# A change to a kernel

A Trainium2 kernel in raw Bass. Each change is traced through the code before it is run; then its result is given, and at the end why.

## The inputs

From the reference program:

~~~python
D_MODEL = 1024
BATCH = 1
SEQ = 256
DEPTH = 1
PLE_DIM = 256
EPS = 1e-6
GDN_HEADS = 8
GDN_DK = 128
GDN_DV = 128
GDN_CONV = 4
GDN_CHUNK = 64
GDN_QK = GDN_HEADS * GDN_DK
GDN_V = GDN_HEADS * GDN_DV
FOX_HEADS = 16
FOX_HD = 64
FOX_W = FOX_HEADS * FOX_HD
FOX_QBLOCK = 128
N_EXPERTS = 64
TOP_K = 8
D_EXPERT = 256
D_SHARED = 256
ROUTED_SCALE = 2.5
MOE_TOKEN_BLOCK = 128
IN_SPLITS = (2 * GDN_QK + GDN_V, GDN_V, GDN_HEADS, GDN_HEADS, 3 * FOX_W, FOX_HEADS, 2 * D_MODEL)
D_IN = 2 * GDN_QK + 2 * GDN_V + 2 * GDN_HEADS + 3 * FOX_W + FOX_HEADS + 2 * D_MODEL
kernel_name = 'hybrid_gdn_fox_moe_block'
_drawn_inputs = setup_inputs
def setup_inputs(seed: int = 0) -> dict:
    key = jax.random.key(seed)
    ks = jax.random.split(key, 32)
    f32 = jnp.float32
    L = DEPTH
    def nrm(k, shape, fan_in):
        return jax.random.normal(k, shape, f32) * (fan_in ** -0.5)
    def gain(k, shape):
        return 1.0 + 0.05 * jax.random.normal(k, shape, f32)
    dt = jnp.exp(jax.random.uniform(ks[5], (L, GDN_HEADS), f32, math.log(1e-3), math.log(0.1)))
    return {
        'x': jax.random.normal(ks[0], (BATCH, SEQ, D_MODEL), f32),
        'p': jax.random.normal(ks[1], (DEPTH, BATCH, SEQ, PLE_DIM), f32),
        'norm_mix': gain(ks[2], (L, D_MODEL)),
        'w_in': nrm(ks[3], (L, D_MODEL, D_IN), D_MODEL),
        'conv_w': nrm(ks[4], (L, GDN_CONV, 2 * GDN_QK + GDN_V), GDN_CONV),
        'a_log': jnp.log(jax.random.uniform(ks[6], (L, GDN_HEADS), f32, 1.0, 16.0)),
        'dt_bias': dt + jnp.log(-jnp.expm1(-dt)),
        'gdn_norm': gain(ks[7], (L, GDN_DV)),
        'fox_f_bias': 3.0 + 0.5 * jax.random.normal(ks[8], (L, FOX_HEADS), f32),
        'q_norm': gain(ks[9], (L, FOX_HD)),
        'k_norm': gain(ks[10], (L, FOX_HD)),
        'w_branch_gdn': nrm(ks[11], (L, GDN_V, D_MODEL), GDN_V),
        'w_branch_fox': nrm(ks[12], (L, FOX_W, D_MODEL), FOX_W),
        'w_out': nrm(ks[13], (L, D_MODEL, D_MODEL), D_MODEL),
        'norm_ffn': gain(ks[14], (L, D_MODEL)),
        'w_router': nrm(ks[15], (L, D_MODEL, N_EXPERTS), D_MODEL),
        'router_bias': 0.01 * jax.random.normal(ks[16], (L, N_EXPERTS), f32),
        'we_gate': nrm(ks[17], (L, N_EXPERTS, D_MODEL, D_EXPERT), D_MODEL),
        'we_up': nrm(ks[18], (L, N_EXPERTS, D_MODEL, D_EXPERT), D_MODEL),
        'we_down': nrm(ks[19], (L, N_EXPERTS, D_EXPERT, D_MODEL), D_EXPERT),
        'ws_gate': nrm(ks[20], (L, D_MODEL, D_SHARED), D_MODEL),
        'ws_up': nrm(ks[21], (L, D_MODEL, D_SHARED), D_MODEL),
        'ws_down': nrm(ks[22], (L, D_SHARED, D_MODEL), D_SHARED),
        'w_ple': nrm(ks[23], (L, PLE_DIM, D_MODEL), PLE_DIM),
        'ple_norm': gain(ks[24], (L, D_MODEL)),
        'ple_gate_norm': gain(ks[25], (L, D_MODEL)),
        'w_ple_gate': nrm(ks[26], (L, D_MODEL, D_MODEL), D_MODEL),
    }
def setup_inputs(seed=0):
    import zlib
    import numpy as np
    out = dict(_drawn_inputs(seed))
    spreads = {}
    factors = {'ple_norm': 3.012, 'ple_gate_norm': 7.603}
    for name, (base, spread) in spreads.items():
        noise = np.random.default_rng([zlib.crc32(name.encode()), seed]).standard_normal(out[name].shape)
        drawn = base * np.exp(spread * noise) if base else spread * noise
        out[name] = jnp.asarray(drawn.astype(out[name].dtype))
    for name, factor in factors.items():
        out[name] = (out[name] * factor).astype(out[name].dtype)
    return out
~~~

## The kernel

This version passes the check below. Parts that the changes do not touch are left out, as marked.

~~~python
from contextlib import ExitStack
import concourse.bass as bass
from concourse import mybir
P = 128
F32 = mybir.dt.float32
BF16 = mybir.dt.bfloat16
ALU = mybir.AluOpType
ACT = mybir.ActivationFunctionType
AX = mybir.AxisListType
S, D = 256, 1024
NT = S // P
KC = D // P
GH, DK = 8, 128
FH, FD = 16, 64
NE, TOPK, DE = 64, 8, 256
ROUTED_SCALE = 2.5
EPS = 1e-6
BLK = 32
# ... lines 19 to 21 left out
WT = 512
A_SLOTS = 3
CAP = 32
PAIRS = NE // 2
EW = KC * DE
PAIR_WORDS = 6 * EW
LOOKAHEAD = 4
SLOTS = 3
TURNS = tuple(len(range(i, PAIRS, SLOTS)) for i in range(SLOTS))
# ... lines 31 to 38 left out
TQ_BESIDE = {4 + i: f"tq.{n}.{j}" for i, (j, n) in enumerate(TQ_ORDER)}
# ... lines 40 to 45 left out
HC = KC // 2
LO, HI = slice(0, HC), slice(HC, KC)
# ... lines 48 to 93 left out
def placed(fills):
    opened, turn, at = [0] * 8, {}, {}
    for name, banks in fills:
        i = turn.get(banks, 0)
        turn[banks] = i + 1
# ... lines 99 to 102 left out
def program(nc, x, p, norm_mix, w_in, conv_w, a_log, dt_bias, gdn_norm, fox_f_bias, q_norm, k_norm,
            w_branch_gdn, w_branch_fox, w_out, norm_ffn, w_router, router_bias, we_gate, we_up, we_down,
            ws_gate, ws_up, ws_down, w_ple, ple_norm, ple_gate_norm, w_ple_gate, out):
    ctx = ExitStack()
    with ctx:
        def sb(name, shape, dt=F32):
            return ctx.enter_context(nc.sbuf_tensor(name, shape, dt))
        def sem(name):
            return ctx.enter_context(nc.semaphore(name))
        bank = [ctx.enter_context(nc.psum_tensor(f"bank{i}", [P, 512], F32)) for i in range(8)]
        h = sb("h", [P, NT, D])
        actT = sb("actT", [P, KC, S])
# ... lines 115 to 123 left out
        rbias = sb("rbias", [P, NE])
        NX = NE + LOOKAHEAD
        posx = sb("posx", [P, NT, NX])
        gparts = sb("gparts", [P, NT, NX, 3], BF16)
        iota = sb("iota", [P, CAP])
        onehot = sb("onehot", [P, NT * 2 * CAP], BF16)
# ... lines 130 to 132 left out
        pick = sb("pick", [48, 16], BF16)
        gb3 = sb("gb3", [P, 2, 3, 16], BF16)
        cf3 = sb("cf3", [P, NT, 3, 16], BF16)
        passes = sb("passes", [P, 3], mybir.dt.int32)
        gslot = sb("gslot", [P, 1])
        wsm = sb("wsm", [P, KC, 32])
        wrt = sb("wrt", [P, KC, NE])
        stat_used = [0]
        stat = sb("stat", [P, 1000])
        def stats(n):
            lo = stat_used[0]
            stat_used[0] += n
            assert stat_used[0] <= 1000
            return stat[:, lo:lo + n]
        A_WORDS = 45056
        arena = sb("arena", [P, A_WORDS])
        def at(lo, n):
            assert lo + n <= A_WORDS
            return arena[:, lo:lo + n]
        wring = [at(i * KC * WT, KC * WT).rearrange("p (c n) -> p c n", c=KC) for i in range(A_SLOTS)]
        R1 = A_SLOTS * KC * WT
# ... lines 154 to 156 left out
        def prob(lo, n=16):
            return at(lo, n * P).rearrange("p (b t) -> p b t", b=n)
# ... lines 159 to 180 left out
        oT = at(R2 + 4096, 2048).rearrange("p (c t) -> p c t", c=KC)
# ... lines 182 to 186 left out
        ofT = at(TX, 2048).rearrange("p (c t) -> p c t", c=KC)
        mix = at(R1 + 4096, 2048).rearrange("p (n c) -> p n c", n=NT)
        mixf = at(TDT, 2048).rearrange("p (n c) -> p n c", n=NT)
        mixT = at(36864, 2048).rearrange("p (c t) -> p c t", c=KC)
        pair_at = [24576, 12288, 0]
        ering = [at(lo, PAIR_WORDS) for lo in pair_at]
        gu_in = [r[:, 0:4 * EW].rearrange("p (m e w) -> p m e w", m=2, e=2) for r in ering]
        d_in = [r[:, 4 * EW:6 * EW].rearrange("p (e w) -> p e w", e=2) for r in ering]
        D0, D1, D2 = (lo + 4 * EW for lo in pair_at)
# ... lines 196 to 199 left out
        xg = at(B0 + 5120, D).rearrange("p (c s) -> p c s", c=KC)
# ... lines 201 to 204 left out
        hid, sil = at(B0 + 7168, 256), at(B0 + 7424, 256)
        hidT = at(B0 + 7680, 256).rearrange("p (c t) -> p c t", c=2)
        spare = actT[:, :, :].rearrange("p c t -> p (c t)")
        spread = [spare[:, P // 2 * i:P // 2 * (i + 1)].bitcast(BF16) for i in range(SLOTS)]
        spread_last = spare[:, 256:256 + P]
# ... lines 210 to 212 left out
        sgw = at(D1, EW).rearrange("p (c f) -> p c f", c=KC)
        suw = at(D0 + EW, EW).rearrange("p (c f) -> p c f", c=KC)
# ... lines 215 to 218 left out
        wpg = [at(pair_at[2] + i * KC * WT, KC * WT).rearrange("p (c n) -> p c n", c=KC) for i in range(2)]
        gt = at(D2, 2048).rearrange("p (n c) -> p n c", n=NT)
        GC = KC // 2
        GBLOCKS = ((0, 0, 0, WT), (0, 1, WT, D), (1, 1, WT, D), (1, 0, 0, S), (1, 0, S, WT))
        gb00, gb10 = wpg[0][:, 0:GC, :], wpg[0][:, GC:KC, :]
        gb01, gb11 = wpg[1][:, 0:GC, :], wpg[1][:, GC:KC, :]
# ... lines 225 to 228 left out
        def quarters(lo):
            return [at(lo + HC * P * i, HC * P).rearrange("p (c t) -> p c t", c=HC) for i in range(4)]
        left = [actT, oT, ofT, mixT]
        tok = [quarters(lo) for lo in (R1 + 4096, RZ, R1, 0)]
        wdif = [at(lo, HC * WT).rearrange("p (c n) -> p c n", c=HC) for lo in (R1, R1, TV, TPB, R1 + 2048, 2048)]
        holes = (RF + 1536, RF + 3840)
        m1 = [at(lo, WT) for lo in (R1 + 2048, R1 + 3072, holes[0], holes[0], R2 + 4096, TDT)]
        m5 = [at(lo, WT) for lo in (R1 + 2560, R1 + 3584, holes[1], holes[1], R2 + 4608, TDT + WT)]
# ... lines 237 to 264 left out
        oss, orinv, o_normed = sem("oss"), sem("orinv"), sem("o_normed")
        fss, frinv, f_normed = sem("fss"), sem("frinv"), sem("f_normed")
        smax, sexp, sdiv = sem("smax"), sem("sexp"), sem("sdiv")
        mixed = sem("mixed")
        h_ready = sem("h_ready")
        sig_ready = sem("sig_ready")
        gates_ready = sem("gates_ready")
        p_loaded, plen_loaded = sem("p_loaded"), sem("plen_loaded")
# ... lines 273 to 279 stand in the diff
        first_parts, parts_ready, gparts_ready = sem("first_parts"), sem("parts_ready"), sem("gparts_ready")
        passes_ready = sem("passes_ready")
        onehot_ready = sem("onehot_ready")
        xa_filled, xb_filled = sem("xa_filled"), sem("xb_filled")
        xa_ready, xb_ready = sem("xa_ready"), sem("xb_ready")
        place_filled, place_ready = sem("place_filled"), sem("place_ready")
        pgu_filled, psilu, phid_ready = sem("pgu_filled"), sem("psilu"), sem("phid_ready")
        phidT_filled, phidT_ready = sem("phidT_filled"), sem("phidT_ready")
        y_filled = [sem("y0_filled"), sem("y1_filled")]
        y_ready = [sem("y0_ready"), sem("y1_ready")]
        y_high, y_rest, y_mid, y_split = (sem(q) for q in ("y_high", "y_rest", "y_mid", "y_split"))
        last_spread = sem("last_spread")
        spread_made, place_half, iota_moved, gate_mask = (sem(q) for q in ("spread_made", "place_half", "iota_moved", "gate_mask"))
        added = sem("added")
# ... lines 294 to 306 left out
        def wait_filled(eng, name):
            b, turn = place[name]
            eng.wait_ge(filled[b], turn + 1)
        def wait_drained(eng, name):
            b, turn = place[name]
            eng.wait_ge(drained[b], turn + 1)
# ... lines 313 to 328 left out
        def result(p, n, j):
            dst, lo = ((zs, 0), (merge, 0), (merge, D), (mix, 0), (mixf, 0))[p]
            return dst[:, n, lo + WT * j:lo + WT * j + WT]
# ... lines 332 to 355 left out
        fold32, fold64 = sb("fold32", [P, 32]), sb("fold64", [P, NE])
# ... lines 357 to 363 left out
        sg = smallw[:, 0:NT * NE].rearrange("p (n e) -> p n e", n=NT)
        sel = smallw[:, NT * NE:2 * NT * NE].rearrange("p (n e) -> p n e", n=NT)
        gates = gbT[:, 0:NT * NE].rearrange("p (n e) -> p n e", n=NT)
        chosen = gbT[:, NT * NE:2 * NT * NE].rearrange("p (n e) -> p n e", n=NT)
# ... lines 368 to 371 left out
        def _(sp):
# ... lines 373 to 408 left out
            sp.dma_start(rbias[:, :], router_bias.to_broadcast([P, NE])).then_inc(router_loaded, 16)
# ... lines 410 to 426 left out
            for t in range(3, len(wtiles) - 1):
                if t == W_FOX + 5:
                    box_blocks()
                if t == W_PAIRED + 1:
                    unbox_inverses()
                load(t)
            for g in range(8):
                wait_drained(sp, f"pv.{g}")
# ... lines 435 to 448 stand in the diff
            sp.wait_ge(c11_made, YA_ + 1)
            load_gate_up(0, slice(0, 2))
            load(len(wtiles) - 1)
            wait_filled(sp, "yf.D")
            sp.dma_start(ngain, norm_ffn.to_broadcast([P, D])).then_inc(ngain_loaded, 16)
            for n, j in BLOCKS:
                wait_drained(sp, f"mT.{n}.{j}")
            sp.dma_start(sgw, ws_gate[0].rearrange("(q c) f -> q c f", c=KC)).then_inc(sgw_loaded, 16)
            load_gate_up(1, slice(2, 4))
            wait_filled(sp, "wo.D")
            load_gate_up(2, slice(4, 6))
# ... lines 460 to 462 left out
            sp.dma_start(suw, ws_up[0].rearrange("(q c) f -> q c f", c=KC)).then_inc(suw_loaded, 16)
            load_down(2, slice(4, 6))
            sp.wait_ge(sgw_read, 1)
            load_down(1, slice(2, 4))
# ... lines 467 to 471 left out
            load_down(0, slice(0, 2))
            with sp.Fori(0, PAIRS // SLOTS - 1) as k:
                for s in range(SLOTS):
                    load_pair(s, bass.ds(k * 6 + (6 + 2 * s), 2), k * SLOTS + (s + 1))
            for i in range(PAIRS // SLOTS * SLOTS, PAIRS):
                load_pair(i % SLOTS, slice(2 * i, 2 * i + 2), i - SLOTS + 1)
            sp.wait_ge(passes_ready, 1)
            np_sp = sp.value_load(passes[0:1, 0:1], min_val=1, max_val=P // CAP)
            with sp.If(np_sp > 1):
                with sp.Fori(1, np_sp) as r:
                    with sp.Fori(0, PAIRS // SLOTS) as k:
                        for s in range(SLOTS):
                            load_pair(s, bass.ds(k * 6 + 2 * s, 2), r * PAIRS + k * SLOTS + (s - 1))
                    for i in range(PAIRS // SLOTS * SLOTS, PAIRS):
                        load_pair(i % SLOTS, slice(2 * i, 2 * i + 2), r * PAIRS + (i - 1))
            sp.wait_ge(pgu_filled, sp.value_load(passes[0:1, 2:3], min_val=PAIRS - 2, max_val=PAIRS * (P // CAP) - 2))
            for j in range(2):
                sp.dma_start(wpg[j], w_ple_gate[0].rearrange("(c q) n -> q c n", q=P)[:, :, WT * j:WT * j + WT]).then_inc(wpg_loaded, 16)
            for i, (n, _, lo, hi) in enumerate(GBLOCKS):
                sp.wait_ge(out_ready, i + 1)
                sp.dma_start(out[0, n * P:(n + 1) * P, lo:hi], gt[:, n, lo:hi]).then_inc(out_stored, 16)
            sp.wait_ge(out_stored, 16 * len(GBLOCKS))
        @block.gpsimd
        def _(pool):
# ... lines 496 to 511 left out
            g.iota(iota[:, :], [[1, CAP]], base=0, channel_multiplier=0, allow_small_or_imprecise_dtypes=True).then_inc(consts, 1)
            og = own_gate[:, :].rearrange("p (b k) -> p b k", b=4)
            seq(select(og, ones[:, 0:12].rearrange("p (b k) -> p b k", b=4), ALU.is_ge, 0.0, 0, [[-CAP, 4], [0, 3]], 1))
            select(og, og, ALU.is_ge, 0.0, CAP - 1, [[CAP, 4], [0, 3]], -1).then_inc(gate_mask, 1)
# ... lines 516 to 526 left out
            seq(g.memset(pick[:, :], 0.0))
            for k in range(3):
                ins = select(pick[:, :], pick[:, :], ALU.not_equal, 1.0, -16 * k, [[-1, 16]], 1)
# ... lines 530 to 537 left out
            for i, (j, n) in enumerate(TQ_ORDER):
# ... lines 539 to 566 left out
        def _(act):
# ... lines 568 to 573 left out
            def squares(k, src, junk, ready=None):
                for n in range(NT):
                    if ready is None:
# ... lines 577 to 580 left out
            def drain(name, dst, func=ACT.Copy, cols_used=512, **kw):
# ... lines 582 to 589 left out
            for c in range(4):
                ins = a.activation(actT[:, 4 + c, P:S], ps("xT.1.1")[:, c * P:c * P + P], ACT.Copy, scale=dve_cols[:, c:c + 1])
# ... lines 592 to 598 left out
            def turned(i):
                j, n = TQ_ORDER[i]
                nm = f"tq.{n}.{j}"
                if n == 1 or j > 1:
                    wait_filled(act, nm)
                    a.activation(qk[:, n, WT * j:WT * j + WT], ps(nm)[:, :], ACT.Copy).then_inc(tq_copied, 1)
# ... lines 605 to 607 left out
            for c in range(12):
# ... lines 609 to 612 left out
                a.activation(v, v, ACT.Silu).then_inc(conv_done, 1)
# ... lines 614 to 623 left out
            def halves(name, dst, lo, scale):
                wait_filled(act, name)
                for q in (0, 2 * BLK):
                    rows_ = slice(q + lo, q + lo + BLK)
                    ins = a.activation(dst(rows_, q), ps(name)[rows_, :].rearrange("p (b t) -> p b t", b=2 * GH), ACT.Copy, scale=scale)
                ins.then_inc(drained[place[name][0]], 1)
            def keep(p, i):
                act.wait_ge(half_filled, 3 * p + i + 1)
                a.activation((m1, m5)[i][p], ps(f"{PAIRED[p]}.{'AC'[i]}")[:, :], ACT.Copy).then_inc(kept, 1)
# ... lines 633 to 647 left out
            for j in range(2):
                hi = slice(2 * BLK, P)
                wait_filled(act, f"P6.{j}")
                a.activation(p6[hi, GH * j:GH * j + GH, :], ps(f"P6.{j}")[hi, :].rearrange("p (b t) -> p b t", b=GH), ACT.Copy).then_inc(drained[place[f"P6.{j}"][0]], 1)
            activate(Z_, ACT.Silu, 0, 0)
            for j in range(2):
                lo = slice(0, 2 * BLK)
                wait_filled(act, f"V6.{j}")
                a.activation(vi[lo, GH * j:GH * j + GH, 2 * BLK:P], ps(f"V6.{j}")[lo, :].rearrange("p (b t) -> p b t", b=GH), ACT.Copy, scale=-1.0).then_inc(drained[place[f"V6.{j}"][0]], 1)
            activate(Z_, ACT.Silu, 0, 1)
            for j in range(2):
                hs = slice(4 * j, 4 * j + 4)
# ... lines 660 to 662 left out
            for n, j in BLOCKS[2:]:
                activate(Z_, ACT.Silu, n, j)
# ... lines 665 to 733 left out
            def first_part(n):
                act.wait_ge(xn_ready, NT + 2 * n + 2)
                a.activation(hparts[:, 0, n, :], hn[:, n, :], ACT.Copy).then_inc(first_parts, 1)
# ... lines 737 to 745 left out
            def place_rows(n):
                for j in range(2):
                    act.wait_ge(rows_opened, 2 * n + j + 1)
                    a.activation(bank[2 * n + j][:, :], h[:, n, WT * j:WT * j + WT], ACT.Copy).then_inc(h_placed, 1)
            place_rows(0)
            def shared_silu(n):
                wait_filled(act, f"sh.{n}")
                a.activation(ssil[n], ps(f"sh.{n}")[:, 0:DE], ACT.Silu).then_inc(gu_silu, 1)
            def shared_columns(n):
                act.wait_ge(hidT_filled, n + 1)
                a.activation(shidT[n], bank[6 + n][:, 0:DE].rearrange("p (c t) -> p c t", c=2), ACT.Copy).then_inc(hidT_ready, 1)
            def gathered(t):
                act.wait_ge(xa_filled, t)
                a.activation(xg[:, 0:4, :], bank[5][:, :].rearrange("p (c s) -> p c s", c=4), ACT.Copy).then_inc(xa_ready, 1)
            shared_silu(0)
            place_rows(1)
            shared_columns(0)
            shared_silu(1)
# ... lines 764 to 782 stand in the diff
                act.wait_ge(hsum_right, n + 1)
                a.activation(hn[:, n, :], hsum[:, n, :], ACT.Square, accum_out=ss_x[2][:, n:n + 1]).then_inc(sumsq, 1)
            for i, (dst, b) in enumerate(((g1, 4), (g5, 6))):
                act.wait_ge(pg_filled, (1, 3)[i])
                a.activation(dst, bank[b][:, :], ACT.Copy).then_inc(gkept, 1)
            act.wait_ge(rinv_made, 3 * NT)
            for i, (n, _, lo, hi) in enumerate(GBLOCKS):
                act.wait_ge(gjoined, (1, 3, 5, 6, 7)[i])
                a.activation(gt[:, n, lo:hi], gt[:, n, lo:hi], ACT.Sigmoid, scale=rinv_x[2][:, n:n + 1]).then_inc(sg_ready, 1)
        @block.tensor
        def _(pe):
            t = nc.tensor
            def open_bank(name):
                b, turn = place[name]
                if turn > 0:
                    pe.wait_ge(drained[b], turn)
# ... lines 799 to 801 left out
            def transposes(name, srcs, rows_in=P):
                o = open_bank(name)
                for i, v in enumerate(srcs):
# ... lines 805 to 807 left out
            def part_transposes(name, srcs):
                o = open_bank(name)[0:48, 0:P].bitcast(BF16)
                for i, v in enumerate(srcs):
                    ins = t.transpose(o[:, i * P:i * P + P], v.rearrange("p k b -> p (k b)"), identb[:, :])
                close(ins, name)
            def project(name, w, n, lhs=actT):
                o = open_bank(name)
                for c in range(KC):
                    ins = t.matmul(o[:, :], lhs[:, c, n * P:n * P + P], w[:, c, :], start=(c == 0), stop=(c == KC - 1))
# ... lines 817 to 867 left out
            def spread_rows(name):
# ... lines 869 to 873 left out
                for i in range(4):
                    ins = t.matmul(o[:, i * P:i * P + P], bc(pick[:, 4 * int(j) + i], 1, P), row, start=True, stop=True)
                close(ins, name)
            def problems(name, lhs, rhs, hs=range(4)):
                o = open_bank(name)
                for i, b in enumerate(hs):
# ... lines 880 to 906 left out
            for c2 in range(12):
# ... lines 908 to 913 left out
                for i in range(2):
                    col = (2 * c2 + i) % 4 * P
                    for c in range(KC):
# ... lines 917 to 919 left out
                        ins = t.matmul(o[:, i * S:i * S + S], w[:, c, col:col + P], actT[:, c, :], start=(c == 0), stop=(c == KC - 1))
# ... lines 921 to 934 left out
                if c2 == 2:
# ... lines 936 to 938 left out
                    for k, m in enumerate((tri, ones)):
                        for n in range(NT):
                            lo = 48 * k + 24 * n
                            ins = t.matmul(o[:, lo:lo + 24], m[:, :], la[:, n, :], start=True, stop=True)
# ... lines 943 to 1003 left out
            def two(name, terms, hs):
                o = open_bank(name)
                for i, b in enumerate(hs):
                    for k, (lhs, rhs) in enumerate(terms):
# ... lines 1008 to 1019 left out
            def key_decays(*js):
                wait_drained(pe, "cT")
                for j in js:
                    o = open_bank(f"cb.{j}")
                    for i in range(2):
                        ins = t.matmul(o[:, i * S:i * S + S], bc(pick[:, 2 * j + i], 1, P), cT3, start=True, stop=True)
# ... lines 1026 to 1053 left out
            def products(g):
                o = [open_bank(f"s.{2 * g + i}") for i in range(2)]
                for i in range(2):
                    hp = slice(FD * i, FD * i + FD)
                    t.matmul(o[i][:, 0:P], foxT[hp, g, 0:P], foxT[hp, 8 + g, 0:P], start=True, stop=True)
                for i in range(2):
                    hp = slice(FD * i, FD * i + FD)
# ... lines 1061 to 1074 left out
            for g in range(8):
# ... lines 1076 to 1092 left out
                for k, (lo, n) in enumerate(((0, 0), (P, 0), (P, 1))):
                    for i in range(2):
                        c = 2 * D + FD * (2 * g + i)
                        ins = t.matmul(o[FD * i:FD * i + FD, lo:lo + P], fox[:, n, c:c + FD], probsT[i][:, k * P:k * P + P],
# ... lines 1097 to 1142 left out
            for c in range(HC):
                for q in range(2):
                    ins = t.matmul(o[NE * q:NE * q + NE, 0:S], wrt[:, HC * q + c, :], actT[:, HC * q + c, :], start=(c == 0), stop=(c == HC - 1))
            close(ins, "routerT")
            pe.wait_ge(sgw_loaded, 16)
            def shared(n, w, lo, chunks=range(KC)):
                o = ps(f"sh.{n}")
                for c in chunks:
                    ins = t.matmul(o[:, lo:lo + DE], actT[:, c, n * P:n * P + P], w[:, c, :], start=(c == 0), stop=(c == KC - 1))
# ... lines 1152 to 1157 left out
            def shared_columns(n):
# ... lines 1159 to 1161 left out
            def shared_down(n):
                pe.wait_ge(hidT_ready, n + 1)
                for j in range(2):
                    for c in range(2):
                        ins = t.matmul(bank[2 * n + j][:, :], shidT[n][:, c, :], sdw[:, c, WT * j:WT * j + WT],
                                       start=False, stop=False, skip_group_check=True)
# ... lines 1168 to 1172 left out
            for n in range(NT):
                ins = t.matmul(o[:, NE * n:NE * n + NE], routerT[:, n * P:n * P + P], fold64[:, :], start=True, stop=True)
            close(ins, "router")
            shared(0, sgw, 0, range(2, KC))
# ... lines 1177 to 1179 left out
            pe.wait_ge(onehot_ready, 1)
            o = open_bank("rank")
            t.matmul(o[:, 0:2 * NE], stri[:, :], chosen[:, :, :], start=True, stop=True)
            close(t.matmul(o[:, 2 * NE:4 * NE], ones[:, :], chosen[:, :, :], start=True, stop=True), "rank")
            shared(1, sgw, 0, range(4, KC)).then_inc(sgw_read, 1)
            pe.wait_ge(suw_loaded, 16)
            close(shared(0, suw, DE), "sh.0")
            shared(1, suw, DE, range(0, 4))
# ... lines 1188 to 1191 left out
            shared_columns(0)
            close(shared(1, suw, DE, range(4, KC)), "sh.1")
            def gather(t_):
                pe.wait_ge(onehot_ready, t_ + 1)
                for half, s in ((0, xa_filled), (1, xb_filled)):
                    for c in range(4):
                        for n in range(NT):
                            for k in range(3):
                                ins = t.matmul(bank[5 + half][:, c * P + n * 2 * CAP:c * P + (n + 1) * 2 * CAP], hparts[:, k, n, (4 * half + c) * P:(4 * half + c + 1) * P],
                                               onehot[:, n * 2 * CAP:(n + 1) * 2 * CAP], start=(k == 0), stop=(k == 2))
                    ins.then_inc(s, 1)
            def places(e2):
                t.transpose(bank[7][:, DE:DE + CAP * 2].bitcast(BF16), onehot[:, :], identb[:, :])
                t.matmul(bank[7][:, 400:412], onehot[:, :], gparts[:, :, e2, :], start=True, stop=True).then_inc(place_filled, 1)
            def add_parts(s):
                for j in range(2):
                    for k in range(3):
                        for n in range(NT):
                            hp = slice(2 * CAP * n, 2 * CAP * n + 2 * CAP)
                            ins = t.matmul(bank[2 * n + j][:, :], spread[s][hp, :], yparts[hp, k, WT * j:WT * j + WT],
                                           start=False, stop=False, skip_group_check=True)
                ins.then_inc(added, 1)
            def add_whole():
                for j in range(2):
                    for n in range(NT):
                        hp = slice(2 * CAP * n, 2 * CAP * n + 2 * CAP)
                        ins = t.matmul(bank[2 * n + j][:, :], spread_last[hp, :], y[hp, WT * j:WT * j + WT],
                                       start=False, stop=False, skip_group_check=True)
                ins.then_inc(added, 1)
            pe.wait_ge(parts_ready, NT)
            wait_drained(pe, "rank")
            pe.wait_ge(hidT_ready, 1)
            gather(1)
            pe.wait_ge(gparts_ready, 1)
            places(slice(0, 2))
# ... lines 1227 to 1241 stand in the diff
                    columns(1)
                if prev is None:
                    pe.wait_ge(last_spread, splits + 1)
                    add_whole()
                else:
                    pe.wait_ge(y_split, splits)
                    add_parts(prev)
                pe.wait_ge(phid_ready, before + 1)
                if columns is not None:
                    pe.wait_ge(hidT_ready, 2)
# ... lines 1252 to 1288 stand in the diff
            pe.wait_ge(y_ready[1], last + 1)
            pe.wait_ge(place_ready, last + 1)
            pe.wait_ge(last_spread, np_pe + 1)
            for n in range(NT):
                hp = slice(2 * CAP * n, 2 * CAP * n + 2 * CAP)
                for j in range(2):
                    t.matmul(bank[2 * n + j][:, :], spread_last[hp, :], y[hp, WT * j:WT * j + WT],
                             start=False, stop=True, skip_group_check=True).then_inc(added, 1)
            for n in range(NT):
                pe.wait_ge(hsum_left, n + 1)
                pe.wait_ge(hsum_right, n + 1)
                for j in range(2):
                    for c in range(4):
# ... lines 1302 to 1311 left out
            gate_product(bank[5][:, :], actT[:, GC:KC, 0:P], gb10)
# ... lines 1313 to 1326 left out
            for half in range(2):
                gate_product(bank[half][:, 0:S], actT[:, GC:KC, P:S], gdif[:, :, half * S:half * S + S])
        @block.vector
        def _(dve):
# ... lines 1331 to 1357 left out
            def split(q, done):
# ... lines 1359 to 1362 left out
                v.tensor_tensor(gb3[:, q, 2, :], r2, gb3[:, q, 1, :], ALU.subtract).then_inc(done, 1)
# ... lines 1364 to 1367 left out
            for fold, k in ((fold32, 32), (fold64, NE)):
# ... lines 1369 to 1623 left out
            def gated(n, j, lo=0):
                return merge[:, n, lo + WT * j:lo + WT * j + WT]
# ... lines 1626 to 1751 left out
            def normed(n):
                dve.wait_ge(rinv_made, NT + n + 1)
                for j in range(2):
                    cs_ = slice(HC * j, HC * j + HC)
                    v.scalar_tensor_tensor(out=hn[:, n, WT * j:WT * j + WT].rearrange("p (c q) -> p c q", c=HC),
                                           in0=h[:, n, :].rearrange("p (q c) -> p c q", c=KC)[:, cs_, :], scalar=rinv_x[1][:, n:n + 1],
                                           in1=ngain.rearrange("p (q c) -> p c q", c=KC)[:, cs_, :], op0=ALU.mult, op1=ALU.mult).then_inc(xn_ready, 1)
# ... lines 1759 to 1768 left out
            ready(3, "wo.D")
            normed(1)
            embedding(0, 1)
            embedding(1, 0)
            def rest_of_parts(n):
                dve.wait_ge(first_parts, n + 1)
                dve.wait_ge(xn_ready, 3 * NT)
                for j in range(2):
# ... lines 1777 to 1782 stand in the diff
            wait_drained(dve, "e.1.1")
            for j in range(2):
                v.memset(y[:, WT * j:WT * j + WT], 0.0).then_inc(y_ready[j], 1)
            wait_drained(dve, "router")
            for n in range(NT):
                seq(v.tensor_tensor(sel[:, n, :], sg[:, n, :], rbias[:, :], ALU.add))
                seq(v.max(top[:, n, :], sel[:, n, :]))
                seq(v.match_replace(out=gates[:, n, :], in_to_replace=top[:, n, :], in_values=sel[:, n, :], imm_value=-1e30))
                ins = v.tensor_tensor(chosen[:, n, :], gates[:, n, :], sel[:, n, :], ALU.not_equal)
                if n == 1:
                    ins.then_inc(onehot_ready, 1)
                else:
                    seq(ins)
            dve.wait_ge(onehot_ready, 1)
# ... lines 1797 to 1801 left out
            def shared_hidden(n):
                dve.wait_ge(gu_silu, n + 1)
                up = ps(f"sh.{n}")[:, DE:2 * DE].rearrange("p (q c) -> p c q", c=2)
                close(v.tensor_tensor(shid[n].rearrange("p (c q) -> p c q", c=2), ssil[n].rearrange("p (q c) -> p c q", c=2), up, ALU.mult), f"sh.{n}")
            wait_filled(dve, "rank")
            px = posx[:, :, 0:NE]
            seq(v.tensor_scalar(px, ps("rank")[:, 0:2 * NE].rearrange("p (n c) -> p n c", n=NT), 1.0, None, ALU.add))
            seq(v.tensor_tensor(px, px, chosen[:, :, :], ALU.mult))
            seq(v.tensor_scalar(px, px, -1.0, None, ALU.add))
            seq(v.tensor_scalar(posx[:, :, NE:NX], posx[:, :, 0:LOOKAHEAD], -float(CAP), None, ALU.add))
            close(v.tensor_reduce(gsum[:, 0, 0:1], ps("rank")[:, 2 * NE:4 * NE], AX.X, ALU.max), "rank")
            wait_drained(dve, "rank")
            m, q = gsum[:, 0, 0:1], gsum[:, 0, 1:2]
            seq(v.tensor_scalar(q, m, float(CAP), 1.0, ALU.is_gt, ALU.add))
            for k in range(2, P // CAP):
                seq(v.scalar_tensor_tensor(out=q, in0=m, scalar=float(CAP * k), in1=q, op0=ALU.is_gt, op1=ALU.add))
            seq(v.tensor_copy(passes[:, 0:1], q))
            seq(v.tensor_scalar(passes[:, 1:2], q, float(PAIRS // 2), None, ALU.mult))
            v.tensor_scalar(passes[:, 2:3], q, float(PAIRS), -2.0, ALU.mult, ALU.add).then_inc(passes_ready, 1)
            r1 = sel[:, :, :]
            gp = lambda k: gparts[:, :, 0:NE, k]
            seq(v.tensor_copy(gp(0), gates[:, :, :]))
            seq(v.tensor_tensor(r1, gates[:, :, :], gp(0), ALU.subtract))
            seq(v.tensor_copy(gp(1), r1))
            seq(v.tensor_tensor(gp(2), r1, gp(1), ALU.subtract))
            v.tensor_copy(gparts[:, :, NE:NX, :], gparts[:, :, 0:LOOKAHEAD, :]).then_inc(gparts_ready, 1)
            dve.wait_ge(passes_ready, 1)
            def place_tokens(e2):
                dst = onehot[:, :].rearrange("p (n e s) -> p n e s", n=NT, e=2)
# ... lines 1831 to 1837 stand in the diff
                dve.wait_ge(xb_filled, t)
                v.tensor_copy(xg[:, 4:8, :], bank[6][:, :].rearrange("p (c s) -> p c s", c=4)).then_inc(xb_ready, 1)
                dve.wait_ge(place_filled, t)
                seq(v.tensor_copy(spread[s], bank[7][:, DE:DE + CAP * 2].bitcast(BF16)))
                seq(v.tensor_tensor(gpart[:, :], bank[7][:, 400:412], own_gate[:, :], ALU.mult))
                v.tensor_reduce(gslot[:, :], gpart[:, :], AX.X, ALU.add).then_inc(place_ready, 1)
            dve.wait_ge(gate_mask, 1)
# ... lines 1845 to 1856 stand in the diff
                dve.wait_ge(phid_ready, before + 1)
                v.tensor_tensor(gpart[:, :], bank[7][:, 400:412], own_gate[:, :], ALU.mult).then_inc(place_half, 1)
# ... lines 1859 to 1872 stand in the diff
                dve.wait_ge(y_high, splits + 1)
                v.tensor_tensor(y, y, yparts[:, 0, :], ALU.subtract).then_inc(y_rest, 1)
                dve.wait_ge(y_rest, splits + 1)
# ... lines 1876 to 1891 stand in the diff
            for n in range(NT):
                for j in range(2):
                    dve.wait_ge(hidT_filled, NT + 2 * n + j + 1)
                    src = bank[2 * n + j][:, :].rearrange("p (a b) -> p a b", a=4)
                    v.tensor_tensor(actT[:, 4 * j:4 * j + 4, n * P:n * P + P], src, bc(cols[:, R_NPG + 4 * j:R_NPG + 4 * j + 4], 2, P), ALU.mult).then_inc(hT_ready, 1)
            dve.wait_ge(hT_ready, 2 * NT)
            a00, a01 = actT[:, 0:GC, 0:P], actT[:, GC:KC, 0:P]
            a10, a11 = actT[:, 0:GC, P:S], actT[:, GC:KC, P:S]
            dve.wait_ge(added, np_dve * PAIRS + 4)
# ... lines 1901 to 1912 left out
            def gated_out(i):
                n, _, lo, hi = GBLOCKS[i]
                dve.wait_ge(sg_ready, i + 1)
                o = gt[:, n, lo:hi]
                seq(v.scalar_tensor_tensor(out=o, in0=e_t[:, n, lo:hi], scalar=e_ri[:, n:n + 1], in1=o, op0=ALU.mult, op1=ALU.mult))
                v.tensor_tensor(o, o, hsum[:, n, lo:hi], ALU.add).then_inc(out_ready, 1)
# ... lines 1919 to 1945 left out
_INS = ['x', 'p', 'norm_mix', 'w_in', 'conv_w', 'a_log', 'dt_bias', 'gdn_norm', 'fox_f_bias', 'q_norm', 'k_norm',
        'w_branch_gdn', 'w_branch_fox', 'w_out', 'norm_ffn', 'w_router', 'router_bias', 'we_gate', 'we_up', 'we_down',
# ... lines 1948 to 1962 left out
~~~

## The check

Each version is built for the chip and then run in the instruction-level simulator with its race detector on. The run must end, and the outputs must be finite and agree with the reference within bounds. A version can fail by a data race, a semaphore race, a deadlock, NaN or inf, wrong values, a read of memory that it has not written, or a refusal by the build. The simulator fills memory that was never written with NaN and refuses most reads of bytes that still belong to an earlier tile.

## Change 1, to the kernel above

~~~diff
--- before.py
+++ after.py
@@ -273,7 +273,8 @@
         sdw_loaded = sem("sdw_loaded")
         ess, erinv, hT_ready = sem("ess"), sem("erinv"), sem("hT_ready")
         sgw_loaded, suw_loaded, sgw_read, ngain_loaded = (sem(q) for q in ("sgw_loaded", "suw_loaded", "sgw_read", "ngain_loaded"))
-        gu_loaded = [sem(f"gu_loaded{i}") for i in range(SLOTS)]
+        gate_loaded, up_loaded = ([sem(f"{q}_loaded{i}") for i in range(SLOTS)] for q in ("gate", "up"))
+        pgate_filled = sem("pgate_filled")
         d_loaded = [sem(f"d_loaded{i}") for i in range(SLOTS)]
         gu_silu = sem("gu_silu")
         hidT_filled, hidT_ready = sem("hidT_filled"), sem("hidT_ready")
@@ -435,14 +436,20 @@
             sp.dma_start(p_t, p[0, 0].rearrange("(n q) c -> q n c", q=P)).then_inc(p_loaded, 16)
             sp.dma_start(wple, w_ple[0].rearrange("(c q) d -> q c d", q=P)).then_inc(p_loaded, 16)
             sp.dma_start(plen, ple_norm.to_broadcast([P, D])).then_inc(plen_loaded, 16)
+            def load_gate(s, pick):
+                sp.dma_start(gu_in[s][:, 0], we_gate[0, pick].rearrange("e (q c) f -> q e (c f)", c=KC)).then_inc(gate_loaded[s], 16)
+            def load_up(s, pick):
+                sp.dma_start(gu_in[s][:, 1], we_up[0, pick].rearrange("e (q c) f -> q e (c f)", c=KC)).then_inc(up_loaded[s], 16)
             def load_gate_up(s, pick):
-                for m, w in enumerate((we_gate, we_up)):
-                    sp.dma_start(gu_in[s][:, m], w[0, pick].rearrange("e (q c) f -> q e (c f)", c=KC)).then_inc(gu_loaded[s], 16)
+                load_gate(s, pick)
+                load_up(s, pick)
             def load_down(s, pick):
                 sp.dma_start(d_in[s], we_down[0, pick].rearrange("e (q c) d -> q e (c d)", c=2)).then_inc(d_loaded[s], 16)
             def load_pair(s, pick, done):
+                sp.wait_ge(pgate_filled, done)
+                load_gate(s, pick)
                 sp.wait_ge(pgu_filled, done)
-                load_gate_up(s, pick)
+                load_up(s, pick)
                 sp.wait_ge(y_filled[1], done)
                 load_down(s, pick)
             wait_drained(sp, "ya.D")
@@ -764,19 +771,29 @@
             gathered(1)
             shared_columns(1)
             act.wait_ge(passes_ready, 1)
-            np_act = act.value_load(passes[0:1, 1:2], min_val=PAIRS // 2, max_val=PAIRS // 2 * (P // CAP))
-            with act.Fori(0, np_act) as k:
-                for s in range(2):
-                    t = k * 2 + (s + 1)
-                    act.wait_ge(pgu_filled, t)
-                    a.activation(sil, bank[4][:, 0:DE], ACT.Silu).then_inc(psilu, 1)
-                    act.wait_ge(phidT_filled, t)
-                    a.activation(hidT, bank[7][:, 0:DE].rearrange("p (c t) -> p c t", c=2), ACT.Copy).then_inc(phidT_ready, 1)
-                    gathered(k * 2 + (s + 2))
-                    act.wait_ge(y_filled[0], t)
-                    a.activation(y[:, 0:WT], bank[4][:, :], ACT.Copy).then_inc(y_ready[0], 1)
-            for n in range(NT):
-                act.wait_ge(added, np_act * 2 + (2 * n + 2))
+            np_act = act.value_load(passes[0:1, 0:1], min_val=1, max_val=P // CAP)
+            def hidden(t):
+                act.wait_ge(pgu_filled, t)
+                a.activation(sil, bank[4][:, 0:DE], ACT.Silu).then_inc(psilu, 1)
+                act.wait_ge(phidT_filled, t)
+                a.activation(hidT, bank[7][:, 0:DE].rearrange("p (c t) -> p c t", c=2), ACT.Copy).then_inc(phidT_ready, 1)
+            def output(t):
+                act.wait_ge(y_filled[0], t)
+                a.activation(y[:, 0:WT], bank[4][:, :], ACT.Copy).then_inc(y_ready[0], 1)
+            def experts(r):
+                with act.Fori(0, PAIRS - 1) as k:
+                    hidden(r * PAIRS + k + 1)
+                    gathered(r * PAIRS + k + 2)
+                    output(r * PAIRS + k + 1)
+                hidden(r * PAIRS + PAIRS)
+                output(r * PAIRS + PAIRS)
+            experts(0)
+            with act.If(np_act > 1):
+                with act.Fori(1, np_act) as r:
+                    gathered(r * PAIRS + 1)
+                    experts(r)
+            for n in range(NT):
+                act.wait_ge(added, np_act * PAIRS + (2 * n + 2))
                 a.activation(hsum[:, n, WT:D], bank[2 * n + 1][:, :], ACT.Copy).then_inc(hsum_right, 1)
             for n in range(NT):
                 act.wait_ge(hsum_left, n + 1)
@@ -1227,15 +1244,18 @@
             pe.wait_ge(passes_ready, 1)
             np_pe = pe.value_load(passes[0:1, 0:1], min_val=1, max_val=P // CAP)
             def pair(s, prev, before, turn, e2, splits, columns=None):
-                pe.wait_ge(gu_loaded[s], turn * 32)
+                pe.wait_ge(gate_loaded[s], turn * 16)
                 pe.wait_ge(xa_ready, before + 1)
                 pe.wait_ge(xb_ready, before + 1)
                 pe.wait_ge(y_ready[0], before + 1)
-                for c in range(KC):
-                    for i in range(2 * NT):
-                        w = gu_in[s][:, :, i % 2, c * DE:c * DE + DE]
-                        ins = t.matmul(bank[4][i * CAP:i * CAP + CAP, :], xg[:, c, i * CAP:i * CAP + CAP], w, start=(c == 0), stop=(c == KC - 1))
-                ins.then_inc(pgu_filled, 1)
+                for m, done in enumerate((pgate_filled, pgu_filled)):
+                    if m == 1:
+                        pe.wait_ge(up_loaded[s], turn * 16)
+                    for c in range(KC):
+                        for i in range(2 * NT):
+                            ins = t.matmul(bank[4][i * CAP:i * CAP + CAP, m * DE:m * DE + DE], xg[:, c, i * CAP:i * CAP + CAP],
+                                           gu_in[s][:, m, i % 2, c * DE:c * DE + DE], start=(c == 0), stop=(c == KC - 1))
+                    ins.then_inc(done, 1)
                 pe.wait_ge(y_ready[1], before + 1)
                 pe.wait_ge(place_ready, before + 1)
                 if columns is not None:
@@ -1252,37 +1272,49 @@
                 for c in range(2):
                     ins = t.transpose(bank[7][:, c * P:c * P + P], hid[:, c * P:c * P + P], ident[:, :])
                 ins.then_inc(phidT_filled, 1)
-                gather(before + 2)
+                if e2 is not None:
+                    gather(before + 2)
                 pe.wait_ge(phidT_ready, before + 1)
-                places(e2)
+                if e2 is not None:
+                    places(e2)
                 pe.wait_ge(d_loaded[s], turn * 16)
                 for j in range(2):
-                    if j == 1:
+                    if j == 1 and e2 is not None:
                         pe.wait_ge(xa_ready, before + 2)
                     for c in range(2):
                         for i in range(2 * NT):
                             ins = t.matmul(bank[4 + j][i * CAP:i * CAP + CAP, :], hidT[:, c, i * CAP:i * CAP + CAP],
                                            d_in[s][:, i % 2, c * D + WT * j:c * D + WT * j + WT], start=(c == 0), stop=(c == 1))
                     ins.then_inc(y_filled[j], 1)
-            def all_but_last(r, columns=None):
-                pair(0, None, r * PAIRS, r * TURNS[0] + 1, slice(2, 4), r, columns)
-                with pe.Fori(0, PAIRS // SLOTS) as k:
+            def triples(r, lo, hi):
+                with pe.Fori(lo, hi) as k:
                     for i in range(1, SLOTS + 1):
                         s = i % SLOTS
                         pair(s, i - 1, r * PAIRS + k * SLOTS + i, r * TURNS[s] + k + (2 if s == 0 else 1), bass.ds(k * 6 + (2 * i + 2), 2),
                              r * (PAIRS - 1) + k * SLOTS + i)
+            def first_pair(r, columns=None):
+                pair(0, None, r * PAIRS, r * TURNS[0] + 1, slice(2, 4), r, columns)
             def last_pair(r):
-                pair(1, 0, r * PAIRS + (PAIRS - 1), r * TURNS[1] + TURNS[1], slice(NE, NE + 2), r * (PAIRS - 1) + (PAIRS - 1))
+                pair(1, 0, r * PAIRS + (PAIRS - 1), r * TURNS[1] + TURNS[1], None, r * (PAIRS - 1) + (PAIRS - 1))
             wait_drained(pe, "sh.1")
             pe.wait_ge(h_placed, 2 * NT)
-            all_but_last(0, shared_columns)
+            first_pair(0, shared_columns)
+            triples(0, 0, 2)
             pe.wait_ge(sdw_loaded, 16)
-            for n in range(NT):
-                shared_down(n)
+            shared_down(0)
+            triples(0, 2, 4)
+            shared_down(1)
+            triples(0, 4, PAIRS // SLOTS)
             last_pair(0)
             with pe.If(np_pe > 1):
                 with pe.Fori(1, np_pe) as r:
-                    all_but_last(r)
+                    pe.wait_ge(y_ready[1], r * PAIRS + 1)
+                    pe.wait_ge(phidT_ready, r * PAIRS)
+                    pe.wait_ge(place_ready, r * PAIRS)
+                    gather(r * PAIRS + 1)
+                    places(slice(0, 2))
+                    first_pair(r)
+                    triples(r, 0, PAIRS // SLOTS)
                     last_pair(r)
             last = np_pe * PAIRS
             pe.wait_ge(y_ready[0], last + 1)
@@ -1777,6 +1809,8 @@
                     wait_filled(dve, f"hT.{n}.{j}")
                 seq(v.tensor_tensor(hn[:, n, :], hn[:, n, :], hparts[:, 0, n, :], ALU.subtract))
                 seq(v.tensor_copy(hparts[:, 1, n, :], hn[:, n, :]))
+                if n == 1:
+                    shared_hidden(0)
                 v.tensor_tensor(hparts[:, 2, n, :], hn[:, n, :], hparts[:, 1, n, :], ALU.subtract).then_inc(parts_ready, 1)
             rest_of_parts(0)
             embedding(1, 1)
@@ -1831,7 +1865,6 @@
                 return v.tensor_tensor(dst, bc(bc(iota[:, :], 1, 2), 1, NT), bc(posx[:, :, e2], 3, CAP), ALU.is_equal).then_inc(onehot_ready, 1)
             place_tokens(slice(0, 2))
             rest_of_parts(1)
-            shared_hidden(0)
             shared_hidden(1)
             v.memset(spread_last, 0.0).then_inc(last_spread, 1)
             def gathered(t, s):
@@ -1845,12 +1878,13 @@
             gathered(1, 0)
             place_tokens(slice(2, 4))
             np_dve = dve.value_load(passes[0:1, 0:1], min_val=1, max_val=P // CAP)
-            def pair(following, before, e2, splits=None):
+            def hidden(before):
                 dve.wait_ge(psilu, before + 1)
                 dve.wait_ge(place_ready, before + 1)
                 up = bank[4][:, DE:2 * DE].rearrange("p (q c) -> p c q", c=2)
                 v.scalar_tensor_tensor(out=hid.rearrange("p (c q) -> p c q", c=2), in0=sil.rearrange("p (q c) -> p c q", c=2),
                                        scalar=gslot[:, 0:1], in1=up, op0=ALU.mult, op1=ALU.mult).then_inc(phid_ready, 1)
+            def take(following, before):
                 dve.wait_ge(xb_filled, before + 2)
                 v.tensor_copy(xg[:, 4:8, :], bank[6][:, :].rearrange("p (c s) -> p c s", c=4)).then_inc(xb_ready, 1)
                 dve.wait_ge(place_filled, before + 2)
@@ -1859,14 +1893,14 @@
                 v.tensor_copy(spread[following], bank[7][:, DE:DE + CAP * 2].bitcast(BF16)).then_inc(spread_made, 1)
                 dve.wait_ge(place_half, before + 1)
                 v.tensor_reduce(gslot[:, :], gpart[:, :], AX.X, ALU.add).then_inc(place_ready, 1)
-                place_tokens(e2)
-                if splits is None:
-                    dve.wait_ge(spread_made, before)
-                    v.tensor_copy(spread_last, spread[1]).then_inc(last_spread, 1)
+            def output(before):
                 dve.wait_ge(y_filled[1], before + 1)
                 v.tensor_copy(y[:, WT:D], bank[5][:, :]).then_inc(y_ready[1], 1)
-                if splits is None:
-                    return
+            def pair(following, before, e2, splits):
+                hidden(before)
+                take(following, before)
+                place_tokens(e2)
+                output(before)
                 dve.wait_ge(y_ready[0], before + 2)
                 dve.wait_ge(y_ready[1], before + 2)
                 v.tensor_copy(yparts[:, 0, :], y).then_inc(y_high, 1)
@@ -1876,16 +1910,26 @@
                 v.tensor_copy(yparts[:, 1, :], y).then_inc(y_mid, 1)
                 dve.wait_ge(y_mid, splits + 1)
                 v.tensor_tensor(yparts[:, 2, :], y, yparts[:, 1, :], ALU.subtract).then_inc(y_split, 1)
-            with dve.Fori(0, np_dve) as r:
+            def experts(r):
                 pair(1, r * PAIRS, slice(4, 6), r * (PAIRS - 1))
                 with dve.Fori(0, PAIRS // SLOTS) as k:
                     for i in range(1, SLOTS + 1):
                         pair((i + 1) % SLOTS, r * PAIRS + k * SLOTS + i, bass.ds(k * 6 + (2 * i + 4), 2),
                              r * (PAIRS - 1) + k * SLOTS + i)
-                pair(0, r * PAIRS + (PAIRS - 1), slice(NE + 2, NE + 4))
-                dve.wait_ge(onehot_ready, r * PAIRS + (PAIRS + 3))
-                v.tensor_scalar(iota[:, :], iota[:, :], float(CAP), None, ALU.add).then_inc(iota_moved, 1)
-                dve.wait_ge(iota_moved, r + 1)
+                last = r * PAIRS + (PAIRS - 1)
+                hidden(last)
+                dve.wait_ge(spread_made, last)
+                v.tensor_copy(spread_last, spread[1]).then_inc(last_spread, 1)
+                output(last)
+            experts(0)
+            with dve.If(np_dve > 1):
+                with dve.Fori(1, np_dve) as r:
+                    dve.wait_ge(onehot_ready, r * PAIRS + 2)
+                    v.tensor_scalar(iota[:, :], iota[:, :], float(CAP), None, ALU.add).then_inc(iota_moved, 1)
+                    dve.wait_ge(iota_moved, r)
+                    take(0, r * PAIRS - 1)
+                    place_tokens(slice(2, 4))
+                    experts(r)
             for n in range(NT):
                 dve.wait_ge(added, np_dve * PAIRS + (2 * n + 1))
                 v.tensor_copy(hsum[:, n, 0:WT], bank[2 * n][:, :]).then_inc(hsum_left, 1)
~~~

### Trace

1. The hunks in order.
- Semaphores: `gu_loaded` is replaced by `gate_loaded`, `up_loaded` and `pgate_filled`.
- SP: `load_gate_up` splits in two. `load_pair` waits `pgate_filled` before the gate half and `pgu_filled` before the up half.
- ACT: `np_act` now reads `passes[0:1, 0:1]`. The loop becomes `hidden`, `gathered`, `output` over `PAIRS - 1` trips plus a tail, with an `If` for later rounds.
- PE `pair`: gate matmuls go to bank 4 columns 0:256, then up matmuls to 256:512.
- PE: `gather` and `places` are skipped when `e2 is None`. `triples` is split 0-2, 2-4, 4-10 around `shared_down`. Later rounds redo `gather` and `places` at their start.
- DVE: `shared_hidden(0)` moves into `rest_of_parts(1)`.
- DVE: `pair` splits into `hidden`, `take`, `output`. The last pair of a round has no `take` and no `place_tokens`, and the iota move goes into the `If`.

2. Gate and up weights. Can a gate half be overwritten while read? `load_pair(s, ..., k * SLOTS + (s + 1))` at k=0, s=0 waits `pgate_filled` ≥ 1, which pair 0's last gate matmul raises. The Trainium skill's TensorE page says matmuls complete in program order, so all 32 gate matmuls are done. The up half waits `pgu_filled` ≥ 1. PE waits `turn * 16` on each semaphore. The next load of a slot is issued only after PE consumed the previous one, so two loads never share a count. Closed.

3. Bank 4 accumulation. Does the up group's `start=True` harm the gate sums? It clears written-bits over the bank and the 32-row quadrant, not data, as the Trainium skill's PSUM page states. By then each gate column has had its c=7 matmul, and nothing adds to it again. ACT reads columns 0:256 only after `pgu_filled`, so no PE write is in flight there. Each `i` owns its quadrant. Closed.

4. The slot-2 reuse: `wpg` occupies words 0 to 8191 and waits for `passes[0:1, 2:3]`, 32·q − 2 = 30 for q=1. Pair index 29 (slot 2) is the 30th to raise `pgu_filled`, now from its up half, after its gate half. Holds.

5. ACT counts, one round. `gathered(1)` runs before. Trips k=0, 15, 30 call `gathered` with 2, 17, 32. The tail does `hidden(32)` and `output(32)`. PE's initial `gather(1)` plus 31 gathers make `xa_filled` 32, so every ACT wait on `xa_filled` is met. `y_ready[0]` begins at 1 from the memset and ends at 33, which meets `y_ready[0] ≥ last + 1`.

6. Moved `shared_hidden(0)`: does it wait on something behind itself? It waits `gu_silu` ≥ 1, raised by ACT after `sh.0` closes on PE. PE closes `sh.0` before its `parts_ready` wait, so DVE's missing `parts_ready` increment does not block it. The function is defined before `rest_of_parts(1)` is called. Where `shid` lies is left out.

7. `shared_down` is earlier. Is `sdw` loaded in time? The load itself is left out, but SP's printed text after `load_down(0, ...)` holds none, so it precedes it. PE's first pair already needs `d_loaded[0]` ≥ 16, so SP has issued the `sdw` load by then. Additions to banks 0-3 commute. `hidT_ready` ≥ 1 and ≥ 2 are met inside `shared_down`.

8. DVE counts, round 0. `onehot_ready`: 1 from `chosen`, 2 and 3 from the two early placements, then 31 pairs, giving 34. PE's `gather(before + 2)` needs before+3: 3 at before=0, 33 at before=30. Met. `spread_made` reaches 31 after takes 0 to 30, and `dve.wait_ge(spread_made, last)` with last=31 is met. `last_spread` goes from 1 to 2, meeting `np_pe + 1` for one pass.

9. `place_ready`. Its increments printed are `v.tensor_reduce(gslot...)` in `gathered(t, s)`, called once as `gathered(1, 0)`, and the same reduce in `take`. Counting: 1 from `gathered`; take at before=0 gives 2, before=15 gives 17, before=30 gives 32. The last pair calls `hidden(last)`, copies `spread_last`, calls `output(last)`, and has no `take`. `hidden(31)` waits `place_ready` ≥ 32 and passes; PE's last pair, before=31, also waits ≥ 32 and passes. The total stands at 32.

10. What waits higher? After the rounds PE has `last = np_pe * PAIRS`, then the unchanged lines `pe.wait_ge(y_ready[1], last + 1)` and `pe.wait_ge(place_ready, last + 1)`. With one pass that is 33, against 32. Before the change the call `pair(0, r * PAIRS + (PAIRS - 1), slice(NE + 2, NE + 4))` ran the reduce a 32nd time inside the loop, making 33. The removed call carried the increment, while the wait stayed.

11. Does a second pass supply it? In the `If`, `take(0, r * PAIRS - 1)` at r=1 adds one, giving 33. Pairs before=32 to 62 add 31, giving 64. PE's final wait is then 2·32 + 1 = 65. Each round supplies exactly 32, and the final wait asks for 32 per round plus one. Short by one for every pass count.

12. Can the next things free PE? DVE, after `experts(0)`, waits `added ≥ np_dve * PAIRS + (2 * n + 1)`. `added` gets 32 from the pairs, and the 33rd comes from the final `spread_last` matmuls behind PE's stuck wait. ACT waits `added` ≥ 34. SP waits `out_ready`. All stand behind PE.

13. Round start, briefly: DVE waits `onehot_ready` ≥ 34 at r=1, which it has. PE waits `y_ready[1]` ≥ 33, `phidT_ready` ≥ 32 and `place_ready` ≥ 32, all reached. `take(0, 31)` waits `place_filled` ≥ 33, raised by PE's round-start `places`. Consistent.

14. Weighing: weights, bank 4, ACT counts and the moved calls hold. One wait is short by one on every schedule and for every pass count: PE's `place_ready` ≥ last + 1. No printed access fails before it. The forecast is a hang after the last expert pair, with PE on `place_ready`, DVE and ACT on `added`, and SP on `out_ready`.

Verdict before the run: it deadlocks (chance of passing: 3 in 100).

### Result

The version deadlocked.

~~~text
DeadlockException: Deadlock detected!
simulate(): machine quiescent with 11 timeline(s) still parked — deadlock:
  The program has branches, so an instruction said to be still to come may never run.
  Core 0: PE is stuck at I-5365 (RegisterAlu, just before kernel.py:1327): place_ready (Sem203) is 32 and must be >= 33. DVE I-6721 (TensorReduce, kernel.py:1895) would have added 1, but DVE has gone past it and it hasn't run.
  Core 0: ACT is stuck at I-986 (Activation, kernel.py:797): added (Sem222) is 32 and must be >= 34. PE I-5367 (Matmult, kernel.py:1327) would add 1, but comes 1 instruction after I-5365, where PE is stuck; 3 more instructions would add to it.
  Core 0: SP is stuck at I-353 (DMACopy, kernel.py:499): out_ready (Sem229) is 0 and must be >= 1. DVE I-6927 (TensorTensor, kernel.py:1962) would add 1, but comes 22 instructions after I-6886, where DVE is stuck; 4 more instructions would add to it.
  Core 0: PL is stuck at I-492 (TensorScalarPtr, kernel.py:527): sumsq (Sem137) is 4 and mus
~~~

## Trying a fix

Steps 9 and 10 found this fault: PE I-5365 stops because `place_ready` is 32 and must be >= 33. Each round now supplies 32 increments, so the wait must ask for `last`, not for the lookahead reduce that change 1 removed. The message is cut at PL.

~~~diff
--- before.py
+++ after.py
@@ -1320,5 +1320,5 @@
             pe.wait_ge(y_ready[0], last + 1)
             pe.wait_ge(y_ready[1], last + 1)
-            pe.wait_ge(place_ready, last + 1)
+            pe.wait_ge(place_ready, last)
             pe.wait_ge(last_spread, np_pe + 1)
             for n in range(NT):
~~~

The count is 32 after one round and 64 after two, exactly `last`, and it covers every DVE read of bank 7 for placements. `y_ready` still reaches `last + 1` through its memset, and `last_spread` reaches `np_pe + 1`, so those waits stay. PE then raises `added` for DVE and ACT. The risk is a fault in the final phase, partly left out, that the hang hid; the printed bank reads are all covered by waits, so a pass is likely. Chance of passing: 90 in 100.

The patched version passed the check.

The run confirms that with the wait at `last` the program ends with right outputs in the simulator; the patched version was not run on a chip. It cures the fault and gives up no overlap. The last pair's `pe.wait_ge(place_ready, before + 1)` already asks PE for the same count, so the patched line adds no order and could go altogether. A second pass is not shown to have run.

## Why change 1 failed

The rule is the code's arithmetic: a wait may ask for no more increments than the program raises. Before change 1, `place_ready` at `last + 1` ordered DVE's reads of the last pair's lookahead placement in bank 7 before PE's closing work; that placement is no longer written. A chip would hang too, since its semaphore also never reaches 33.

The trace in hindsight. The forecast was right and by the true cause. Steps 9 to 11 decided it and hold on a recount, step 11's second pass by arithmetic alone.

Step 7's placing of the `sdw` load ("so it precedes it") rested on left-out lines; the queue that issues it is not printed. The run got past `shared_down`, which settles that doubt for this schedule. Step 6 left the place of `shid` open, and the patched version's pass settles it for the simulator. Step 13's second pass is not shown to have run.

To carry over. When a change skips the last trip's prefetch for the next item, recount every semaphore that the skipped work raised and compare it with each later wait, above all the unchanged ones after the loop that ask for one more than the trip count.
